# A change to a kernel

A Trainium2 kernel in raw Bass. Each change is traced through the code before it is run; then its result is given, and at the end why.

## The inputs

From the reference program:

~~~python
D_MODEL = 1024
BATCH = 1
SEQ = 1024
DEPTH = 1
DEC_BATCH = 8
DEC_SEQ = 4
PAST_LEN = 1024
PAGE_SIZE = 128
HEAD_DIM = 64
N_HEADS_A = D_MODEL // HEAD_DIM
D_ATTN = N_HEADS_A * HEAD_DIM
DILATED_BRANCHES = ((128, 1), (512, 4), (2048, 16))
MAX_WINDOW = max(w for w, _ in DILATED_BRANCHES)
BLK = 128
ATTN_SCALE = HEAD_DIM ** -0.5
N_BUCKETS = 32
MAX_EXACT = N_BUCKETS // 2
MAX_DISTANCE = MAX_WINDOW
SSM_HEAD_DIM = 64
N_HEADS_S = D_MODEL // SSM_HEAD_DIM
D_SSM = N_HEADS_S * SSM_HEAD_DIM
SSM_GROUPS = 2
D_STATE = 128
CONV_WIDTH = 4
CONV_DIM = D_SSM + 2 * SSM_GROUPS * D_STATE
SSD_CHUNK = 128
D_MIX = D_ATTN + D_SSM
D_IN_PROJ = 3 * D_ATTN + D_SSM + CONV_DIM + N_HEADS_S
D_FF = 4 * D_MODEL
EPS = 1e-6
kernel_name = 'hymba_dilated_ssd_decoder_step'
_drawn_inputs = setup_inputs
def setup_inputs(seed: int = 0) -> dict:
    key = jax.random.key(seed)
    ks = jax.random.split(key, 24)
    nrm = jax.random.normal
    win_buf = min(MAX_WINDOW, PAST_LEN)
    def gain(k, n):
        return 1.0 + 0.05 * nrm(k, (DEPTH, n), jnp.float32)
    dt0 = jnp.exp(jax.random.uniform(ks[12], (DEPTH, N_HEADS_S), jnp.float32, math.log(1e-3), math.log(1e-1)))
    return {
        'x_prompt': nrm(ks[0], (BATCH, SEQ, D_MODEL), jnp.float32),
        'x_sample': nrm(ks[1], (DEC_BATCH, DEC_SEQ, D_MODEL), jnp.float32),
        'cache_attn_k': nrm(ks[2], (DEPTH, DEC_BATCH, win_buf, N_HEADS_A, HEAD_DIM), jnp.float32),
        'cache_attn_v': nrm(ks[3], (DEPTH, DEC_BATCH, win_buf, N_HEADS_A, HEAD_DIM), jnp.float32),
        'state_conv': nrm(ks[4], (DEPTH, DEC_BATCH, CONV_WIDTH - 1, CONV_DIM), jnp.float32),
        'state_ssm': 0.1 * nrm(ks[5], (DEPTH, DEC_BATCH, N_HEADS_S, SSM_HEAD_DIM, D_STATE), jnp.float32),
        'norm_mix': gain(ks[6], D_MODEL),
        'w_in': nrm(ks[7], (DEPTH, D_MODEL, D_IN_PROJ), jnp.float32) * D_MODEL ** -0.5,
        'q_norm': gain(ks[8], HEAD_DIM),
        'k_norm': gain(ks[9], HEAD_DIM),
        'rel_bias': 0.5 * nrm(ks[10], (N_BUCKETS, N_HEADS_A), jnp.float32),
        'conv_w': nrm(ks[11], (DEPTH, CONV_WIDTH, CONV_DIM), jnp.float32) * CONV_WIDTH ** -0.5,
        'conv_b': 0.01 * nrm(ks[13], (DEPTH, CONV_DIM), jnp.float32),
        'dt_bias': dt0 + jnp.log(-jnp.expm1(-dt0)),
        'a_log': jnp.log(jax.random.uniform(ks[14], (DEPTH, N_HEADS_S), jnp.float32, 1.0, 16.0)),
        'd_skip': 1.0 + 0.1 * nrm(ks[15], (DEPTH, N_HEADS_S), jnp.float32),
        'ssm_norm': gain(ks[16], D_SSM),
        'w_out': nrm(ks[17], (DEPTH, D_MIX, D_MODEL), jnp.float32) * D_MIX ** -0.5,
        'norm_ffn': gain(ks[18], D_MODEL),
        'w_up': nrm(ks[19], (DEPTH, D_MODEL, D_FF), jnp.float32) * D_MODEL ** -0.5,
        'w_down': nrm(ks[20], (DEPTH, D_FF, D_MODEL), jnp.float32) * D_FF ** -0.5,
    }
def setup_inputs(seed=0):
    import zlib
    import numpy as np
    out = dict(_drawn_inputs(seed))
    spreads = {}
    factors = {'q_norm': 8.0, 'conv_b': 2.808}
    for name, (base, spread) in spreads.items():
        noise = np.random.default_rng([zlib.crc32(name.encode()), seed]).standard_normal(out[name].shape)
        drawn = base * np.exp(spread * noise) if base else spread * noise
        out[name] = jnp.asarray(drawn.astype(out[name].dtype))
    for name, factor in factors.items():
        out[name] = (out[name] * factor).astype(out[name].dtype)
    return out
~~~

## The kernel

This version passes the check below. Parts that the changes do not touch are left out, as marked.

~~~python
import math
from contextlib import ExitStack
from dataclasses import dataclass
import numpy as np
import concourse.bass as bass
from concourse import mybir
from concourse.alu_op_type import AluOpType as ALU
ACT = mybir.ActivationFunctionType
F32 = mybir.dt.float32
F32R = mybir.dt.float32r
AX = mybir.AxisListType.X
P = 128
D = 1024
KD = D // P
SEQ = 1024
NT = SEQ // P
NB_DEC, T_DEC = 8, 4
NS = NB_DEC * T_DEC
NTOK = SEQ + NS
NPAD = SEQ + P
PAST = 1024
HD = 64
NH = D // HD
NPAIR = NH // 2
XBC = 1536
NSTATE = 128
WIDTH = 4
DFF = 4 * D
EPS = 1e-6
QK_TILES, XBC_TILES, Z_TILES = 2 * KD, XBC // P, KD
# ... lines 31 to 34 left out
LMAX = PAST + T_DEC - 1
# ... lines 36 to 38 left out
NKEY = FAR + DENSE + T_DEC
VT = (FAR + DENSE) // P
NG = 3
TG = NTOK // NG
# ... lines 43 to 46 left out
C_IDENT, C_UPPER, C_LOWER, C_ONES, C_HEADONE = 0, P, 2 * P, 3 * P, 4 * P
C_UPPER_S, C_LOWER_S = 5 * P, 5 * P + NS
C_BMASK = C_LOWER_S + NS
C_BROW = C_BMASK + NB_DEC * NS
C_DIAG = C_BROW + NB_DEC
C_SEL = C_DIAG + D
C_END = C_SEL + T_DEC
def shape_constants():
    c = np.zeros((P, C_END), np.float32)
    r = np.arange(P)
    c[:, C_IDENT:C_IDENT + P] = np.eye(P)
    c[:, C_UPPER:C_UPPER + P] = r[:, None] <= r[None, :]
# ... lines 59 to 71 stand in the diff
    return c
def distance_constants():
    dist = LMAX - np.arange(LLEN)
    exact = NBUCKET // 2
    df = np.maximum(dist, 1).astype(np.float32)
    top = max(w for w, _ in BRANCHES)
    large = exact + (np.log(df / np.float32(exact)) / np.float32(math.log(top / exact))
                     * np.float32(NBUCKET - exact)).astype(np.int32)
    bucket = np.where(dist < exact, np.maximum(dist, 0), np.minimum(large, NBUCKET - 1))
    out = np.zeros((NBUCKET + 1, LLEN), np.float32)
    out[bucket, np.arange(LLEN)] = 1.0
    count = sum(((dist >= 0) & (dist <= w) & (dist % d == 0)).astype(np.int32) for w, d in BRANCHES)
    out[NBUCKET] = np.where(count > 0, np.log(np.maximum(count, 1)), NEG)
# ... lines 85 to 91 left out
        self.dram = dram
# ... lines 93 to 123 left out
    def c(self, start, width, rows=P):
        return self.const[0:rows, start:start + width]
# ... lines 126 to 131 left out
def skew_sample(kit, eng):
    dram = kit.dram
    table_of, rows = dram["table"].tensor, dram["bias_sample"].rearrange("(h t) c -> h t c", h=NH)
# ... lines 135 to 141 left out
class Ring:
    def __init__(self, kit, mem):
        def sb(n, d=F32):
            return mem.enter_context(kit.nc.sbuf_tensor(n, [P, 2, D], d))
        self.raw = sb("w_raw")
        self.hi, self.lo = (sb(n, F32R)[:].rearrange("p j (k m) -> p j k m", k=KD) for n in ("w_hi", "w_lo"))
        self.loaded = kit.sems("w_loaded", 2)
# ... lines 149 to 178 left out
V_ORDER = (0, 1, 3, 2)
DT_GROUP, V_PARTS = 2, 4
V_WIDTH = (VW, VW, VW + NH, VW)
NTT = NT + 1
def project(kit, small, ring, x_hi, x_lo, x_rinv, neg_a):
    nc, dram = kit.nc, kit.dram
# ... lines 185 to 188 left out
    with ExitStack() as mem:
        def sb(n, s, d=F32):
            return mem.enter_context(nc.sbuf_tensor(n, s, d))
# ... lines 192 to 211 left out
        acc = [mem.enter_context(nc.psum_tensor(f"proj_ps{j}", [P, 3 * 512], F32)) for j in range(2)]
# ... lines 213 to 220 left out
        dist_made, dist_copied, zeroed, q_scaled = (kit.sems(n) for n in ("dist_made", "dist_copied", "proj_zeroed",
# ... lines 222 to 233 left out
        with nc.Block() as block:
            @block.sync
            def _(sp):
# ... lines 237 to 271 left out
                for n, (o, t) in enumerate(items):
                    s, rows, g = n % 3, rows_of(t), V_ORDER[o]
# ... lines 274 to 345 left out
            def _(pe):
# ... lines 347 to 392 left out
                for g, (c, w) in enumerate(GROUPS):
# ... lines 394 to 396 left out
                    if g == 1:
                        for t in range(NTT):
                            rows = rows_of(t)
# ... lines 400 to 405 left out
                for n, (o, t) in enumerate(items):
                    rows, w = rows_of(t), V_WIDTH[o]
# ... lines 408 to 428 left out
            def _(act):
# ... lines 430 to 490 left out
                def keep_v(n):
                    o, t = items[n]
                    s, rows = n % 3, rows_of(t)
# ... lines 494 to 520 left out
            def _(dve):
# ... lines 522 to 569 left out
                def keep_dt(n):
                    t = items[n][1]
                    rows = rows_of(t)
# ... lines 573 to 608 left out
def weave(kit, block, opening, ring, x_hi, x_lo, x_rinv, neg_a):
    nc, dram = kit.nc, kit.dram
    score, piece = tick_table()
    FIRST, LAST = min(score), max(piece) + 2
    NX, NZ, BASE = XBC_TILES, Z_TILES, QK_TILES
    ND = NX + NZ
    UNITS = 3 * KD
# ... lines 616 to 629 left out
    total = sum(pe_cost(n) for n in range(FIRST, LAST + 1)) + 0.48 * UNITS * ND
# ... lines 631 to 677 left out
    with ExitStack() as mem:
        def sb(n, s, d=F32):
            return mem.enter_context(nc.sbuf_tensor(n, s, d))
# ... lines 681 to 692 left out
        half, th = sb("silu_half", [P, PRE]), sb("silu_tanh", [P, CONV])
        dta, cum_t = sb("ssd_dta", [P, NT, NH]), oT[:, 0:P]
        acc = mem.enter_context(nc.psum_tensor("dense_ps", [P, 3 * 512], F32))
        s_ps = mem.enter_context(nc.psum_tensor("att_s_ps", [P, 1024], F32))
        t_ps = [mem.enter_context(nc.psum_tensor(f"att_t_ps{j}", [P, 512], F32)) for j in range(2)]
# ... lines 698 to 760 left out
        def _(pool):
# ... lines 762 to 772 left out
            def keep_tail(d):
                pool.wait_ge(evicted, 3 * (d + 1))
                rows = pre[:, SEQ:PRE + T_DEC].rearrange("p (b t) -> p b t", b=NB_DEC + 1)
# ... lines 776 to 800 left out
        def _(pe):
# ... lines 802 to 861 left out
            steps = dta[:].rearrange("p n h -> p (n h)")
# ... lines 863 to 879 left out
        def _(dve):
# ... lines 881 to 911 left out
            def evict(d):
                dve.wait_ge(ring.made, BASE + d + 1)
                if d < NX:
# ... lines 915 to 918 left out
                    for g, (c, w) in enumerate(GROUPS):
                        wp = min(w, SEQ - c)
                        mv = dve.tensor_tensor(pre[:, WIDTH - 1 + c:WIDTH - 1 + c + wp], bank(acc, c, wp),
                                               x_rinv[:, c:c + wp], ALU.mult)
                        if wp < w:
                            mv = dve.tensor_tensor(sample(pre)[:, :, WIDTH - 1:],
# ... lines 925 to 985 left out
        def _(act):
# ... lines 987 to 1035 left out
            def store_feat(d):
                if d < NX:
                    rows = dram["xbc"][d * P:(d + 1) * P, :]
# ... lines 1039 to 1042 left out
                else:
                    rows = dram["z"][(d - NX) * P:(d - NX + 1) * P, :]
                    for g, (c, w) in enumerate(GROUPS if d == ND - 1 else ((0, NTOK),)):
                        act.wait_ge(activated, d + g + 1)
                        act.dma_start(rows[:, c:c + w], half[:, c:c + w]).then_inc(feat_stored, 16)
# ... lines 1048 to 1052 left out
            act.activation(cum_t, pv_ps[:, 3 * P:4 * P], ACT.Copy).then_inc(opening.sums_kept, 1)
            act.wait_ge(opening.sums_kept, 1)
            act.dma_start(dram["cum_rows"], cum_t).then_inc(opening.rows_stored, 16)
            act.activation(opening.cum[:].rearrange("p n h -> p (n h)"), pv_ps[:, 0:P], ACT.Copy).then_inc(opening.sums_kept, 1)
            act.activation(opening.decays[:].rearrange("p s n h -> p (s n h)"), pv_ps[:, 0:3 * P],
                           ACT.Exp).then_inc(opening.sums_kept, 1)
            for n in range(FIRST - 1, END + 1):
# ... lines 1060 to 1068 left out
                if n >= 0 and h < NH:
                    if n % TICKS == 1:
                        cast_k(h)
                        cast_q(h, slice(0, HD))
                    if n % TICKS == 2:
                        cast_q(h, slice(HD, P))
# ... lines 1075 to 1106 left out
class Opening:
    def __init__(self, kit, mem):
        def sb(n, s):
            return mem.enter_context(kit.nc.sbuf_tensor(n, s, F32))
# ... lines 1111 to 1116 stand in the diff
            return mem.enter_context(kit.nc.sbuf_tensor(n, s, F32))
# ... lines 1118 to 1123 stand in the diff
        sp.dma_start(self.w_raw[:, u % 2, :], dram["w_out"][o, :, s * D:(s + 1) * D]).then_inc(self.w_loaded[u % 2], 16)
    def load_a(self, sp, dram, k):
        sp.dma_start(self.stage[:, k % 3, 0:SEQ], dram["mix"][k * P:(k + 1) * P, :]).then_inc(self.a_loaded[k % 3], 16)
    def load(self, sp, dram):
# ... lines 1128 to 1133 stand in the diff
            self.load_a(sp, dram, k)
KP = 2
# ... lines 1136 to 1139 left out
def mixers(kit, block, opening, woven, ahead, skip, y_all, y_sums):
    nc, dram = kit.nc, kit.dram
    R = NH * T_DEC
# ... lines 1143 to 1145 left out
    with ExitStack() as mem:
        def sb(n, s, d=F32):
            return mem.enter_context(nc.sbuf_tensor(n, s, d))
        def ps(n, w):
            return mem.enter_context(nc.psum_tensor(n, [P, w], F32))
        dt, cum, decays = opening.dt, opening.cum, opening.decays
        zT, b_tok = sb("ssd_z", [P, KD, P]), sb("ssd_btok", [P, 2 * P])
        q_all, bias, bias_new = sb("sa_q", [P, NPAIR, NS]), sb("sa_bias", [R, NKEYS]), sb("sa_biasnew", [R, T_DEC])
        low, den, rden = sb("sa_min", [R, 1]), sb("sa_den", [R, 1]), sb("sa_rden", [P, 1])
        xdt, xw, xbc_odd = sb("ssd_xdt", [P, D]), sb("ssd_xw", [P, D]), sb("ssd_xbc1", [P, XBC_TILES, P])
# ... lines 1156 to 1159 left out
        y_even, cb, y_odd, mixm_odd = sb("ssd_y0", [P, D]), sb("ssd_cb", [P, 2, P]), sb("ssd_y1", [P, D]), sb("ssd_m1", [P, NH, P])
        mixm, xbc, y = (mixm_even, mixm_odd), (xbc_even, xbc_odd), (y_even, y_odd)
# ... lines 1162 to 1164 left out
        new_stack, state = sb("sa_vnew", [P, D], F32R), sb("ssd_state", [P, D])
        skipped, own = sb("ssd_skip", [P, KD, P]), sb("sa_own", [P, D])
        sq = skipped
        oT = ahead.oT
        x_ps, in_ps, off_ps = (ps(f"ssd_{n}", 512) for n in ("xturn", "in", "off"))
        s_ps = ps("sa_s", 1024)
        misc_ps, y_ps, t_ps = ps("ssd_misc", 512), ps("ssd_yturn", 512), ps("sa_t", 512)
        OUT = 448
        mixed = Mixed()
        loaded, rows_loaded = kit.sems("ssd_loaded", 2), kit.sems("ssd_rows", 2)
        z_loaded = kit.sems("ssd_zloaded")
        (zeroed, x_turned, bcb_made, x_kept, xdt_made, xw_made, btok_kept, cb_masked,
         seg_low, seg_exp, mix_made, in_made, off_made, y_scaled, y_summed, y_turned, skip_made, y_skipped,
# ... lines 1178 to 1191 left out
        mixed.k_used, mixed.in_made, mixed.y_turned, mixed.mix_made = k_used, in_made, y_turned, mix_made
# ... lines 1193 to 1196 left out
        def heads(ap):
            return ap.rearrange("p (h c) -> p h c", c=HD)
        def per_head(ap, w=HD):
            return ap.unsqueeze(2).broadcast_to([P, ap.shape[1], w])
        def half(g):
# ... lines 1202 to 1277 left out
        def _(pe):
# ... lines 1279 to 1301 left out
            def sample_values(b, t):
# ... lines 1303 to 1314 left out
                first, second = (high_by_low, stacked) if t == VT - 1 else (stacked, high_by_low)
# ... lines 1316 to 1441 left out
        def _(pool):
            def place(b):
                if b:
                    pool.wait_ge(k_used, KB * b)
                for h in range(2):
                    if b or h:
                        pool.wait_ge(placed, 2 * b + h)
                    rows = q_diag[h * HD:(h + 1) * HD]
# ... lines 1450 to 1473 left out
            def sum_squares(n):
                by_group = sq[:].rearrange("p (g f) t -> p g f t", g=2)
# ... lines 1476 to 1602 left out
        def _(dve):
# ... lines 1604 to 1682 left out
            def keep_out(b):
                dve.wait_ge(gathered, b + 1)
                dve.tensor_copy(oT[:, :, b * T_DEC:(b + 1) * T_DEC],
                                t_ps[:, OUT:OUT + KD * T_DEC].rearrange("p (f t) -> p f t", f=KD)).then_inc(o_kept, 1)
# ... lines 1687 to 1733 left out
def outward(kit, block, mixed, ahead, spent, neg_a, skip, gain, gain_ffn, h, y_sums):
    nc, dram = kit.nc, kit.dram
    sums, sq = y_sums[:, 0, :], y_sums[:, 1, :]
    QS = KD * KD
    PIECES = [7 + KD * (i // 3) + (0, 3, 6)[i % 3] for i in range(2 * NB_DEC)]
    OFF_AT = {q: i // 2 for i, q in enumerate(PIECES) if i % 2 == 0}
    STATE_AT = {q: i // 2 for i, q in enumerate(PIECES) if i % 2 == 1}
# ... lines 1741 to 1743 left out
    with ExitStack() as mem:
        def sb(n, s, d=F32):
            return mem.enter_context(nc.sbuf_tensor(n, s, d))
        w_raw, stage, oT, xbc, zT, dt = ahead.w_raw, ahead.stage, ahead.oT, ahead.xbc, ahead.zT, ahead.dt
        with ExitStack() as early:
# ... lines 1749 to 1761 stand in the diff
        yT = h[:, :, SEQ:NTOK]
# ... lines 1763 to 1772 stand in the diff
        with ExitStack() as early:
            in_ps, off_ps = (early.enter_context(nc.psum_tensor(f"ss_{n}", [P, D], F32)) for n in ("in", "off"))
# ... lines 1775 to 1781 stand in the diff
        x_loaded, part_stored = kit.sems("wo_x", 3), kit.sems("part_stored", 3)
        a_hi_made, a_lo_made, as_made, a_used, b_used = (kit.sems(f"mix_{n}") for n in ("hi", "lo", "sample", "used", "bused"))
# ... lines 1784 to 1786 left out
        ys_squared, ys_summed, ys_floored, ys_rooted, ys_scaled, ys_hi, ys_lo = (kit.sems(f"ys_{n}") for n in (
# ... lines 1788 to 1790 left out
        (dta_made, x_turned, bc_made, sums_made, kept, cb_masked, steps_made, seg_made, seg_exp, mix_made, xdt_made,
         xw_made, in_made, in_kept, zeroed, owned, off_made, off_summed, state_made, total_made, total_exp, decayed,
         updated, y_turned, finish) = (kit.sems(f"ss_{n}") for n in (
             "dta_done", "xturned", "bc", "sums", "kept", "cbm", "stepsd", "segd", "sege", "mixd", "xdtd", "xwd",
             "ind", "ink", "zero", "owned", "offd", "offs", "std", "totm", "tote", "dec", "upd", "yturned", "finish"))
        x_hi_made, x_lo_made = kit.sems("ffn_xhi"), kit.sems("ffn_xlo")
        ffn_summed, ffn_rooted, ffn_inverted, eps_set = (kit.sems(f"ffn_{n}") for n in ("summed", "rooted", "inverted", "eps"))
        retired = kit.retired
        spent.close()
        kit.open_part(primed=True)
        f_loaded, f_hi_made, f_split, f_used = (kit.sems(f"wf_{n}", 2) for n in ("loaded", "hi", "split", "used"))
        up_made, relued, r_squared, r_hi_made, r_split = (kit.sems(f"ff_{n}", 2) for n in ("up", "relu", "sq", "hi", "split"))
        down_made, f_added, y_stored = kit.sems("ff_down", 2), kit.sems("ff_added", 2), kit.sems("ff_stored")
        acc = [acc_b, acc_a]
# ... lines 1805 to 1812 stand in the diff
                    body(i, n)
                for n in range(2):
# ... lines 1815 to 1818 left out
        def _(pool):
            skip_x, sum_squares = mixed.pool_tail
            pool.wait_ge(mixed.k_used, mixed.scores)
            for u in range(2 * KD):
# ... lines 1823 to 1828 left out
                elif u >= 2:
# ... lines 1830 to 1854 left out
        def _(sp):
# ... lines 1856 to 1867 left out
            def load_state(b):
                if b >= 3:
                    sp.wait_ge(state_stored[b % 3], 16 * (b // 3))
                sp.dma_start(state[:, b % 3, :], dram["state_in"][b]).then_inc(state_loaded[b % 3], 16)
            for k in range(3, KD):
                sp.wait_ge(a_lo_made, k - 2)
                ahead.load_a(sp, dram, k)
                if k == 4:
                    sp.wait_ge(mixed.gated, mixed.chunks)
                    sp.wait_ge(mixed.in_made, 2 * mixed.chunks)
# ... lines 1878 to 1881 left out
            for q in range(QS):
# ... lines 1883 to 1888 left out
                if q - 5 in STATE_AT and STATE_AT[q - 5] + 3 < NB_DEC:
                    load_state(STATE_AT[q - 5] + 3)
# ... lines 1891 to 1917 left out
        def _(pe):
# ... lines 1919 to 1931 left out
                if k == KD - 1 and o < KD - 1 and NG - 1 in groups:
                    mm.then_inc(w_used, 1)
# ... lines 1934 to 1947 stand in the diff
                    pe.wait_ge(updated, b)
# ... lines 1949 to 1957 stand in the diff
            pe.wait_ge(mixed.y_summed, 2 * mixed.chunks)
            pe.wait_ge(mixed.state_summed, 2 * mixed.chunks)
# ... lines 1960 to 1967 left out
                if k == 5:
                    norm_sums(last)
# ... lines 1970 to 1992 stand in the diff
                else:
                    if q == 0:
                        pe.wait_ge(as_made, 2)
                    step(q, (2,))
                if q == KD:
# ... lines 1998 to 2006 stand in the diff
                if q in STATE_AT:
# ... lines 2008 to 2016 stand in the diff
                pe.wait_ge(w_split, u + 1)
                for k in range(KD):
# ... lines 2019 to 2027 left out
                                           stop=(k == KD - 1 and wt is w_lo))
                return mm
# ... lines 2030 to 2040 stand in the diff
            pe.wait_ge(ys_lo, 1)
# ... lines 2042 to 2047 left out
            def chunk(i, first):
                for f in range(FT):
# ... lines 2050 to 2059 left out
                    for k in range(KD):
                        if first and f == 0:
                            pe.wait_ge(x_lo_made, k + 1)
                            if k == KD - 3:
                                pe.wait_ge(summed, KD - 1)
                                for c, w in GROUPS:
                                    mm = pe.matmul(bank(acc[1], c, w), kit.c(C_ONES, P), sums[:, c:c + w],
# ... lines 2067 to 2096 left out
        def _(act):
            def cast_a(k):
                act.wait_ge(a_loaded[k % 3], 16 * (k // 3 + 1))
                act.activation(m_hi[:, k, 0:SEQ], stage[:, k % 3, 0:SEQ], ACT.Copy).then_inc(a_hi_made, 1)
            square = mixed.act_tail
            act.wait_ge(mixed.k_used, mixed.scores)
            act.wait_ge(mixed.in_made, 2 * mixed.chunks - 2)
            act.wait_ge(mixed.mix_made, 4 * mixed.chunks)
# ... lines 2105 to 2114 left out
            act.wait_ge(mixed.o_kept, NB_DEC)
            act.activation(m_hi[:, :, SEQ:NTOK], oT[:], ACT.Copy).then_inc(as_made, 1)
# ... lines 2117 to 2138 stand in the diff
                act.wait_ge(a_used, k + 1)
                act.wait_ge(y_scaled, k + 1)
                act.activation(m_hi[:, k, 0:SEQ], h[:, k, 0:SEQ], ACT.Copy).then_inc(b_hi_made, 1)
            for k in range(KD):
                cast_b(k)
                if k == 3:
                    act.wait_ge(finish, 5)
                    act.activation(sq_s[:], yT, ACT.Square).then_inc(ys_squared, 1)
            act.wait_ge(ys_floored, 2)
            act.activation(root_s[:], root_s[:], ACT.Sqrt).then_inc(ys_rooted, 1)
            act.wait_ge(ys_scaled, 1)
            act.activation(m_hi[:, :, SEQ:NTOK], yT, ACT.Copy).then_inc(ys_hi, 1)
            for j in range(3):
                act.wait_ge(state_stored[j], 16 * len(range(j, NB_DEC, 3)))
# ... lines 2153 to 2157 left out
            def cast_x(k):
                act.wait_ge(b_used, k + 1)
                act.activation(m_hi[:, k, :], h[:, k, :], ACT.Copy, scale=gain_ffn[:, k:k + 1]).then_inc(x_hi_made, 1)
# ... lines 2161 to 2169 left out
            act.activation(grouped(rinv), in_banks(acc[1]), ACT.Sqrt, bias=eps[:], scale=1.0 / D).then_inc(ffn_rooted, 1)
            act.wait_ge(kit.primed, kit.primes)
            with act.Fori(0, NFC) as i:
                for f in range(FT):
# ... lines 2174 to 2181 left out
                    act.activation(r_hi[:, f, :], r_sq[:, j, :], ACT.Copy).then_inc(r_hi_made[j], 1)
# ... lines 2183 to 2189 left out
        def _(dve):
# ... lines 2191 to 2198 left out
            def evict(o):
# ... lines 2200 to 2204 left out
                for c, w in GROUPS:
                    dve.tensor_tensor(stage[:, o % 3, c:c + w], stage[:, o % 3, c:c + w], bank(acc_a, c, w),
                                      ALU.add).then_inc(half_evicted, 1)
            def own_rows(b):
                if b >= 2:
                    dve.wait_ge(state_made, b - 1)
                if b == 0:
# ... lines 2212 to 2231 stand in the diff
                dve.wait_ge(decayed, b + 1)
                dve.tensor_tensor(state[:, b % 3, :], state[:, b % 3, :], in_ps[:], ALU.add).then_inc(updated, 1)
            def scale(k):
                dve.wait_ge(y_rooted, k // (KD // 2) + 1)
                dve.scalar_tensor_tensor(out=h[:, k, 0:SEQ], in0=h[:, k, 0:SEQ], scalar=gain[:, k:k + 1],
# ... lines 2237 to 2252 left out
            split_a(6)
            split_a(7)
# ... lines 2255 to 2307 stand in the diff
                                      ALU.add).then_inc(finish, 1)
                    dve.wait_ge(finish, 4)
# ... lines 2310 to 2315 stand in the diff
                              ALU.add).then_inc(ys_floored, 1)
            dve.wait_ge(ys_floored, 1)
            dve.reciprocal(root_s[:], root_s[:]).then_inc(ys_floored, 1)
            dve.wait_ge(ys_rooted, 1)
            for k in range(KD):
                mv = dve.scalar_tensor_tensor(out=h[:, k, SEQ:NTOK], in0=h[:, k, SEQ:NTOK], scalar=gain[:, k:k + 1],
                                              in1=root_s[:, k // (KD // 2), :], op0=ALU.mult, op1=ALU.mult)
            mv.then_inc(ys_scaled, 1)
            dve.wait_ge(ys_hi, 1)
            dve.tensor_tensor(m_lo[:, :, SEQ:NTOK], yT, m_hi[:, :, SEQ:NTOK].bitcast(F32),
                              ALU.subtract).then_inc(ys_lo, 1)
            def add_square(o):
# ... lines 2328 to 2330 left out
                dve.tensor_tensor(sums, sums, sq, ALU.add).then_inc(summed, 1)
            def add_part(o):
# ... lines 2333 to 2337 left out
                dve.tensor_tensor(grouped(h[:, o, :]), grouped(h[:, o, :]), in_banks(acc_of(o)),
                                  ALU.add).then_inc(added, 1)
# ... lines 2340 to 2358 left out
            with dve.Fori(0, NFC) as i:
# ... lines 2360 to 2369 left out
                for o in range(KD):
# ... lines 2371 to 2374 left out
                    dve.tensor_tensor(grouped(h[:, o, :]), grouped(h[:, o, :]), in_banks(acc[j]), ALU.add).then_inc(f_added[j], 1)
# ... lines 2376 to 2379 left out
def build(nc, dram):
    with ExitStack() as stack:
        kit = Kit(nc, stack, dram)
# ... lines 2383 to 2401 left out
        ahead = Ahead(kit, stack, ahead_sems)
        second = kit.open_part()
# ... lines 2404 to 2414 left out
def lay_out(a):
    f = {k: np.asarray(v) for k, v in a.items()}
    w_in = f["w_in"][0]
    q, k, v, z, xbc, dt = np.split(w_in, [D, 2 * D, 3 * D, 4 * D, 4 * D + XBC], axis=1)
# ... lines 2419 to 2457 left out
    arrays, dram = {}, {}
    for name, a in lay_out(inputs).items():
        arrays[f"in_{name}"] = a
        dram[name] = nc.dram_tensor(f"in_{name}", a.shape, F32, kind="ExternalInput").ap()
    for name, shape in _OUTS.items():
        dram[name] = nc.dram_tensor(f"out_{name}", shape, F32, kind="ExternalOutput").ap()
    for name, shape in _SCRATCH.items():
        dram[name] = nc.dram_tensor(f"tmp_{name}", shape, F32).ap()
# ... lines 2466 to 2482 left out
    return tuple(np.ascontiguousarray(o) for o in outs)
~~~

## The check

Each version is built for the chip and then run in the instruction-level simulator with its race detector on. The run must end, and the outputs must be finite and agree with the reference within bounds. A version can fail by a data race, a semaphore race, a deadlock, NaN or inf, wrong values, a read of memory that it has not written, or a refusal by the build. The simulator fills memory that was never written with NaN and refuses most reads of bytes that still belong to an earlier tile.

## Change 1, to the kernel above

~~~diff
--- before.py
+++ after.py
@@ -59,13 +59,13 @@
     c[:, C_LOWER:C_LOWER + P] = r[:, None] > r[None, :]
     c[:, C_ONES:C_ONES + P] = 1.0
     c[:, C_HEADONE:C_HEADONE + P] = r[:, None] // HD == r[None, :] // HD
-    s = np.arange(NS)
-    same = s[:, None] // T_DEC == s[None, :] // T_DEC
-    c[:NS, C_UPPER_S:C_UPPER_S + NS] = same & (s[:, None] <= s[None, :])
-    c[:NS, C_LOWER_S:C_LOWER_S + NS] = same & (s[:, None] > s[None, :])
+    s, rs = np.arange(NS), r % NS
+    same = rs[:, None] // T_DEC == s[None, :] // T_DEC
+    c[:, C_UPPER_S:C_UPPER_S + NS] = same & (rs[:, None] <= s[None, :])
+    c[:, C_LOWER_S:C_LOWER_S + NS] = same & (rs[:, None] > s[None, :])
     for b in range(NB_DEC):
         c[:, C_BMASK + b * NS:C_BMASK + (b + 1) * NS] = (s // T_DEC == b)[None, :]
-        c[:NS, C_BROW + b] = s // T_DEC == b
+        c[:, C_BROW + b] = rs // T_DEC == b
     ht = r % (NH * T_DEC)
     c[:, C_DIAG:C_DIAG + D] = ht[:, None] // T_DEC == np.arange(D)[None, :] // HD
     c[:, C_SEL:C_SEL + T_DEC] = ht[:, None] % T_DEC == np.arange(T_DEC)[None, :]
@@ -1111,6 +1111,9 @@
         self.dt, self.cum, self.decays = sb("ssd_dt", [P, NT, NH]), sb("ssd_cum", [P, NT, NH]), sb("ssd_decays", [P, 3, NT, NH])
         self.dt_loaded, self.dta_made, self.sums_made, self.sums_kept, self.rows_stored = (
             kit.sems(f"ssd_{n}") for n in ("dtloaded", "dtadone", "sums", "sumskept", "rowsstored"))
+QUARTERS = P // NS
+HQ = NH // QUARTERS
+WQ = HQ * HD
 class Ahead:
     def __init__(self, kit, mem, sems):
         def sb(n, s):
@@ -1118,6 +1121,7 @@
         self.w_raw, self.stage = sb("wo_raw", [P, 2, D]), sb("stage", [P, 3, NTOK])
         self.oT = sb("sa_oT", [P, NPAIR, NS])
         self.xbc, self.zT, self.dt = sb("ss_xbc", [P, XBC_TILES, NS]), sb("ss_z", [P, KD, NS]), sb("ss_dt", [NS, NH])
+        self.dt_quarters = sb("ss_dt4", [P, HQ])
         self.w_loaded, self.a_loaded, self.loaded = sems
     def load_w(self, sp, dram, u):
         o, s = u % KD, u // KD
@@ -1128,6 +1132,9 @@
         sp.dma_start(self.xbc[:], dram["xbc"][:, SEQ:NTOK].rearrange("(f p) t -> p f t", p=P)).then_inc(self.loaded, 16)
         sp.dma_start(self.zT[:], dram["z"][:, SEQ:NTOK].rearrange("(f p) t -> p f t", p=P)).then_inc(self.loaded, 16)
         sp.dma_start(self.dt[:], dram["dt"][SEQ:NTOK, :]).then_inc(self.loaded, 16)
+        for j in range(QUARTERS):
+            sp.dma_start(self.dt_quarters[j * NS:(j + 1) * NS, :],
+                         dram["dt"][SEQ:NTOK, j * HQ:(j + 1) * HQ]).then_inc(self.loaded, 16)
         for k in range(2):
             self.load_w(sp, dram, k)
         for k in range(3):
@@ -1749,13 +1756,14 @@
             def sb(n, s, d=F32):
                 return early.enter_context(nc.sbuf_tensor(n, s, d))
             state = sb("ss_state", [P, 3, D])
-            x_tok, xdt, xw = sb("ss_x", [NS, D]), sb("ss_xdt", [NS, D]), sb("ss_xw", [NS, D])
+            x_tok, xdt, xw = sb("ss_x", [P, WQ]), sb("ss_xdt", [P, WQ]), sb("ss_xw", [P, WQ])
         def sb(n, s, d=F32):
             return mem.enter_context(nc.sbuf_tensor(n, s, d))
         r_hi, r_sq = sb("r_hi", [P, FT, NTOK], F32R), sb("r_sq", [P, 2, NTOK])
-        off_sum, eps, root_s = sb("ss_offsum", [NS, D]), sb("ffn_eps", [P, 1]), sb("ys_root", [P, 2, NS])
-        decays, dta = sb("ss_decays", [NS, 2, NH]), sb("ss_dta", [NS, NH])
-        total, c_own = sb("ss_total", [P, 2, NH]), sb("ss_cown", [P, 2, 2, NS])
+        eps, root_s = sb("ffn_eps", [P, 1]), sb("ys_root", [P, 2, NS])
+        decays, dta, dta_own = sb("ss_decays", [P, 2, HQ]), sb("ss_dta", [NS, NH]), sb("ss_dtaown", [NS, NB_DEC, NH])
+        total, c_own = sb("ss_total", [P, NB_DEC, NH]), sb("ss_cown", [P, 2, 2, NS])
+        steps, y, skipped = sb("ss_steps", [NS, NH, NS]), sb("ss_y", [P, WQ]), sb("ss_skip", [P, KD, NS])
         w_hi, w_lo = sb("wo_hi", [P, 2, KD, P], F32R), sb("wo_lo", [P, 2, KD, P], F32R)
         m_split = sb("mix_split", [P, KD, 2, NTOK], F32R)
         m_hi, m_lo = m_split[:, :, 0, :], m_split[:, :, 1, :]
@@ -1763,10 +1771,8 @@
         with ExitStack() as early:
             def sb(n, s, d=F32):
                 return early.enter_context(nc.sbuf_tensor(n, s, d))
-            sq_s, b_tok, cb = sb("ys_sq", [P, KD, NS]), sb("ss_btok", [NS, 2 * P]), sb("ss_cb", [NS, 2, NS])
-            steps, mixm = sb("ss_steps", [NS, NH, NS]), sb("ss_m", [NS, NH, NS])
-            y, skipped = sb("ss_y", [NS, D]), sb("ss_skip", [P, KD, NS])
-            b_own, row_own = sb("ss_bown", [NS, 2, 2 * P]), sb("ss_rown", [NS, 2, P])
+            sq_s, b_tok, cb = sb("ys_sq", [P, KD, NS]), sb("ss_btok", [P, P]), sb("ss_cb", [P, NS])
+            b_own, mixm = sb("ss_bown", [P, 2, P]), sb("ss_m", [P, HQ, NS])
         r_lo = mem.enter_context(nc.sbuf_tensor("r_lo", [P, FT, NTOK], F32R))
         relu = stage[:, 0:2, :]
         acc_a = mem.enter_context(nc.psum_tensor("wo_psa", [P, 3 * 512], F32))
@@ -1775,7 +1781,7 @@
             misc_ps = early.enter_context(nc.psum_tensor("ss_misc", [P, 512], F32))
         acc_b = mem.enter_context(nc.psum_tensor("wo_psb", [P, 3 * 512], F32))
         ys_ps = mem.enter_context(nc.psum_tensor("ys_ps", [P, 512], F32))
-        TOTAL = 384
+        TOTAL = 512
         def acc_of(o):
             return acc_a if o % 2 else acc_b
         w_loaded, a_loaded, loaded = ahead.w_loaded, ahead.a_loaded, ahead.loaded
@@ -1805,8 +1811,12 @@
         rinv = y_sums[:, 1, :]
         def heads(ap):
             return ap.rearrange("p (h c) -> p h c", h=NH)
-        def per_head(ap, rows, w=HD):
-            return ap.unsqueeze(2).broadcast_to([rows, NH, w])
+        def per_head(ap, rows, w=HD, n=NH):
+            return ap.unsqueeze(2).broadcast_to([rows, n, w])
+        def quarter(j):
+            return slice(j * NS, (j + 1) * NS)
+        def quarter_heads(ap):
+            return ap.rearrange("p (h c) -> p h c", h=HQ)
         def further_tiles(eng, body):
             with eng.Fori(0, NFC - 1) as i:
                 for n in range(2, 2 * FT):
@@ -1934,14 +1944,11 @@
             def carried(b):
                 pe.wait_ge(owned, b + 1)
                 pe.wait_ge(state_loaded[b % 3], 16 * (b // 3 + 1))
-                if b:
-                    pe.wait_ge(off_summed, b)
-                    pe.wait_ge(total_exp, b)
-                pe.matmul(misc_ps[:, TOTAL:TOTAL + NH], row_own[:, b % 2, :], dta[:], start=True,
-                          stop=True).then_inc(total_made, 1)
-                for g in range(2):
-                    mm = pe.matmul(off_ps[0:NS, g * 512:(g + 1) * 512], c_own[:, b % 2, g, :],
-                                   state[:, b % 3, g * 512:(g + 1) * 512], start=True, stop=True)
+                if b == 0:
+                    pe.wait_ge(seg_exp, 1)
+                for j in range(QUARTERS):
+                    mm = pe.matmul(off_ps[quarter(j), 0:WQ], c_own[:, b % 2, j // 2, :],
+                                   state[:, b % 3, j * WQ:(j + 1) * WQ], start=(b == 0), stop=(b == NB_DEC - 1))
                 mm.then_inc(off_made, 1)
             def grown(b):
                 if b:
@@ -1949,9 +1956,10 @@
                 else:
                     pe.wait_ge(in_kept, 1)
                     pe.wait_ge(xw_made, 1)
-                for g in range(2):
-                    mm = pe.matmul(in_ps[:, g * 512:(g + 1) * 512], b_own[:, b % 2, g * P:(g + 1) * P],
-                                   xw[:, g * 512:(g + 1) * 512], start=True, stop=True)
+                    pe.wait_ge(total_exp, 1)
+                for j in range(QUARTERS):
+                    mm = pe.matmul(in_ps[:, j * WQ:(j + 1) * WQ], b_own[quarter(j), b % 2, :], xw[quarter(j), :],
+                                   start=True, stop=True)
                 mm.then_inc(state_made, 1)
             turn_y, sample_gather, norm_sums = mixed.pe_tail
             last = mixed.chunks - 1
@@ -1970,23 +1978,31 @@
             pe.wait_ge(mixed.y_skipped, 2 * mixed.chunks)
             pe.wait_ge(mixed.o_kept, NB_DEC)
             pe.wait_ge(mixed.norm_kept, mixed.chunks)
-            pe.wait_ge(loaded, 48)
-            for f in range(KD):
-                mm = pe.transpose(in_ps[0:NS, f * P:(f + 1) * P], xbc[:, f, :], kit.c(C_IDENT, P))
+            pe.wait_ge(loaded, 112)
+            for half in range(2):
+                for j in range(QUARTERS):
+                    mm = pe.matmul(in_ps[quarter(j), half * P:(half + 1) * P], xbc[:, 2 * j + half, :], kit.c(C_IDENT, P),
+                                   start=True, stop=True)
             mm.then_inc(x_turned, 1)
-            for g in range(2):
-                pe.transpose(misc_ps[0:NS, g * P:(g + 1) * P], xbc[:, KD + g, :], kit.c(C_IDENT, P))
-            for g in range(2):
-                mm = pe.matmul(misc_ps[0:NS, 2 * P + g * NS:2 * P + (g + 1) * NS], xbc[:, KD + g, :],
-                               xbc[:, KD + 2 + g, :], start=True, stop=True)
+            for j in range(QUARTERS):
+                pe.matmul(misc_ps[quarter(j), 0:P], xbc[:, KD + j // 2, :], kit.c(C_IDENT, P), start=True, stop=True)
+            for j in range(QUARTERS):
+                mm = pe.matmul(misc_ps[quarter(j), P:P + NS], xbc[:, KD + j // 2, :], xbc[:, KD + 2 + j // 2, :],
+                               start=True, stop=True)
             mm.then_inc(bc_made, 1)
             pe.wait_ge(dta_made, 1)
             for s, m in enumerate((C_UPPER_S, C_LOWER_S)):
-                mm = pe.matmul(off_ps[0:NS, 512 + s * NH:512 + (s + 1) * NH], kit.c(m, NS, NS), dta[:], start=True, stop=True)
+                for j in range(QUARTERS):
+                    mm = pe.matmul(off_ps[quarter(j), 512 + s * HQ:512 + (s + 1) * HQ], kit.c(m, NS, NS),
+                                   dta[:, j * HQ:(j + 1) * HQ], start=True, stop=True)
             mm.then_inc(sums_made, 1)
-            pe.wait_ge(steps_made, 1)
-            pe.matmul(off_ps[0:NS, 0:512], kit.c(C_LOWER_S, NS, NS), steps[:].rearrange("p h t -> p (h t)"),
-                      start=True, stop=True).then_inc(seg_made, 1)
+            pe.wait_ge(steps_made, 2)
+            for j in range(QUARTERS):
+                mm = pe.matmul(off_ps[quarter(j), 0:HQ * NS], kit.c(C_LOWER_S, NS, NS),
+                               steps[:, j * HQ:(j + 1) * HQ, :].rearrange("p h t -> p (h t)"), start=True, stop=True)
+            mm.then_inc(seg_made, 1)
+            pe.matmul(in_ps[:, TOTAL:TOTAL + NB_DEC * NH], kit.c(C_ONES, P, NS), dta_own[:].rearrange("p b h -> p (b h)"),
+                      start=True, stop=True).then_inc(total_made, 1)
             for q in range(QS):
                 if q >= KD:
                     step(q)
@@ -1998,9 +2014,10 @@
                     pe.wait_ge(mix_made, 1)
                     pe.wait_ge(xdt_made, 1)
                     pe.wait_ge(kept, 3)
-                    for f in range(NH):
-                        mm = pe.matmul(in_ps[0:NS, f * HD:(f + 1) * HD], mixm[:, f, :], xdt[:, f * HD:(f + 1) * HD],
-                                       start=True, stop=True)
+                    for f in range(HQ):
+                        for j in range(QUARTERS):
+                            mm = pe.matmul(in_ps[quarter(j), f * HD:(f + 1) * HD], mixm[quarter(j), f, :],
+                                           xdt[quarter(j), f * HD:(f + 1) * HD], start=True, stop=True)
                     mm.then_inc(in_made, 1)
                 if q in OFF_AT:
                     carried(OFF_AT[q])
@@ -2008,9 +2025,11 @@
                     grown(STATE_AT[q])
                 if q == TURN_AT:
                     pe.wait_ge(finish, 3)
-                    pe.wait_ge(total_exp, NB_DEC)
-                    for f in range(KD):
-                        mm = pe.transpose(misc_ps[:, f * NS:(f + 1) * NS], y[:, f * P:(f + 1) * P], kit.c(C_IDENT, NS, NS))
+                    for half in range(2):
+                        for j in range(QUARTERS):
+                            f = 2 * j + half
+                            mm = pe.matmul(misc_ps[:, f * NS:(f + 1) * NS], y[quarter(j), half * P:(half + 1) * P],
+                                           kit.c(C_IDENT + j * NS, NS)[quarter(j), :], start=True, stop=True)
                     mm.then_inc(y_turned, 1)
             def products(o, groups):
                 u = KD + o
@@ -2030,11 +2049,9 @@
             pe.wait_ge(finish, 4)
             pe.wait_ge(updated, NB_DEC)
             products(0, (0, 1))
-            pe.wait_ge(ys_squared, 1)
-            for f in range(KD):
-                g = f // (KD // 2)
-                mm = pe.matmul(ys_ps[:, g * NS:(g + 1) * NS], kit.c(C_ONES, P), sq_s[:, f, :],
-                               start=(f % (KD // 2) == 0), stop=(f % (KD // 2) == KD // 2 - 1))
+            pe.wait_ge(ys_squared, 3)
+            for g in range(2):
+                mm = pe.matmul(ys_ps[:, g * NS:(g + 1) * NS], kit.c(C_ONES, P), sq_s[:, g * (KD // 2), :], start=True, stop=True)
             mm.then_inc(ys_summed, 1)
             pe.wait_ge(half_evicted, 3 * KD)
             products(1, (0, 1))
@@ -2117,22 +2134,18 @@
             cast_a(6)
             cast_a(7)
             act.wait_ge(x_turned, 1)
-            act.activation(x_tok[:], in_ps[0:NS, :], ACT.Copy).then_inc(kept, 1)
+            act.activation(x_tok[:], in_ps[:, 0:WQ], ACT.Copy).then_inc(kept, 1)
             act.wait_ge(sums_made, 1)
-            act.activation(decays[:].rearrange("p s h -> p (s h)"), off_ps[0:NS, 512:512 + 2 * NH], ACT.Exp).then_inc(kept, 1)
+            act.activation(decays[:].rearrange("p s h -> p (s h)"), off_ps[:, 512:512 + 2 * HQ], ACT.Exp).then_inc(kept, 1)
             act.wait_ge(seg_made, 1)
-            act.activation(mixm[:].rearrange("p h t -> p (h t)"), off_ps[0:NS, 0:512], ACT.Exp).then_inc(seg_exp, 1)
+            act.activation(mixm[:].rearrange("p h t -> p (h t)"), off_ps[:, 0:HQ * NS], ACT.Exp).then_inc(seg_exp, 1)
             act.wait_ge(bc_made, 1)
-            act.activation(b_tok[:], misc_ps[0:NS, 0:2 * P], ACT.Copy).then_inc(kept, 1)
+            act.activation(b_tok[:], misc_ps[:, 0:P], ACT.Copy).then_inc(kept, 1)
+            act.wait_ge(total_made, 1)
+            act.activation(total[:].rearrange("p b h -> p (b h)"), in_ps[:, TOTAL:TOTAL + NB_DEC * NH], ACT.Exp).then_inc(total_exp, 1)
             for g in range(2):
                 act.activation(y_sums[:, g, 0:SEQ], y_sums[:, g, 0:SEQ], ACT.Sqrt).then_inc(y_rooted, 1)
             for b in range(NB_DEC):
-                act.wait_ge(total_made, b + 1)
-                if b >= 2:
-                    act.wait_ge(decayed, b - 1)
-                if b == 0:
-                    act.wait_ge(cb_masked, 1)
-                act.activation(total[:, b % 2, :], misc_ps[:, TOTAL:TOTAL + NH], ACT.Exp).then_inc(total_exp, 1)
                 act.wait_ge(updated, b + 1)
                 act.dma_start(dram["ssm_s"][b], state[:, b % 3, :]).then_inc(state_stored[b % 3], 16)
             def cast_b(k):
@@ -2212,20 +2225,12 @@
                     dve.wait_ge(kept, 3)
                 dve.tensor_tensor(c_own[:, b % 2], xbc[:, KD + 2:KD + 4, :],
                                   kit.c(C_BMASK + b * NS, NS).unsqueeze(1).broadcast_to([P, 2, NS]), ALU.mult)
-                own = kit.c(C_BROW + b, 1, NS)
-                dve.tensor_tensor(b_own[:, b % 2, :], b_tok[:], own.broadcast_to([NS, 2 * P]), ALU.mult)
-                dve.tensor_tensor(row_own[:, b % 2, :], kit.c(C_ONES, P, NS), own.broadcast_to([NS, P]),
+                dve.tensor_tensor(b_own[:, b % 2, :], b_tok[:], kit.c(C_BROW + b, 1).broadcast_to([P, P]),
                                   ALU.mult).then_inc(owned, 1)
-            def take_off(b):
+            def decay(b):
+                dve.wait_ge(total_exp, 1)
                 dve.wait_ge(off_made, b + 1)
-                if b == 0:
-                    dve.wait_ge(zeroed, 1)
-                else:
-                    dve.wait_ge(off_summed, b)
-                dve.tensor_tensor(off_sum[:], off_sum[:], off_ps[0:NS, :], ALU.add).then_inc(off_summed, 1)
-            def decay(b):
-                dve.wait_ge(total_exp, b + 1)
-                dve.tensor_tensor(heads(state[:, b % 3, :]), heads(state[:, b % 3, :]), per_head(total[:, b % 2, :], P),
+                dve.tensor_tensor(heads(state[:, b % 3, :]), heads(state[:, b % 3, :]), per_head(total[:, b, :], P),
                                   ALU.mult).then_inc(decayed, 1)
             def update(b):
                 dve.wait_ge(state_made, b + 1)
@@ -2255,53 +2260,51 @@
             keep_norm(last)
             dve.wait_ge(as_made, 1)
             dve.tensor_tensor(m_lo[:, :, SEQ:NTOK], oT[:], m_hi[:, :, SEQ:NTOK].bitcast(F32), ALU.subtract).then_inc(as_made, 1)
-            dve.memset(off_sum[:], 0.0).then_inc(zeroed, 1)
             dve.memset(eps[:], EPS).then_inc(eps_set, 1)
-            dve.wait_ge(loaded, 48)
+            dve.wait_ge(loaded, 112)
             dve.tensor_tensor(dta[:], dt[:], neg_a[0:NS, :], ALU.mult).then_inc(dta_made, 1)
             dve.wait_ge(dta_made, 1)
             dve.tensor_tensor(steps[:], kit.c(C_UPPER_S, NS, NS).unsqueeze(1).broadcast_to([NS, NH, NS]),
                               per_head(dta[:], NS, NS), ALU.mult).then_inc(steps_made, 1)
+            dve.tensor_tensor(dta_own[:], dta[:].unsqueeze(1).broadcast_to([NS, NB_DEC, NH]),
+                              per_head(kit.c(C_BROW, NB_DEC, NS), NS, NH, NB_DEC), ALU.mult).then_inc(steps_made, 1)
             dve.wait_ge(kept, 2)
-            dve.tensor_tensor(heads(xdt[:]), heads(x_tok[:]), per_head(dt[:], NS), ALU.mult).then_inc(xdt_made, 1)
+            dve.tensor_tensor(quarter_heads(xdt[:]), quarter_heads(x_tok[:]), per_head(ahead.dt_quarters[:], P, HD, HQ),
+                              ALU.mult).then_inc(xdt_made, 1)
             dve.wait_ge(kept, 3)
-            dve.tensor_tensor(cb[:], misc_ps[0:NS, 2 * P:2 * P + 2 * NS].rearrange("p (g t) -> p g t", g=2),
-                              kit.c(C_UPPER_S, NS, NS).unsqueeze(1).broadcast_to([NS, 2, NS]),
-                              ALU.mult).then_inc(cb_masked, 1)
+            dve.tensor_tensor(cb[:], misc_ps[:, P:P + NS], kit.c(C_UPPER_S, NS), ALU.mult).then_inc(cb_masked, 1)
             dve.wait_ge(cb_masked, 1)
             dve.wait_ge(seg_exp, 1)
-            for g in range(2):
-                mv = dve.tensor_tensor(mixm[:, g * NH // 2:(g + 1) * NH // 2, :], mixm[:, g * NH // 2:(g + 1) * NH // 2, :],
-                                       cb[:, g, :].unsqueeze(1).broadcast_to([NS, NH // 2, NS]), ALU.mult)
-            mv.then_inc(mix_made, 1)
+            dve.tensor_tensor(mixm[:], mixm[:], cb[:].unsqueeze(1).broadcast_to([P, HQ, NS]), ALU.mult).then_inc(mix_made, 1)
             dve.wait_ge(xdt_made, 1)
-            dve.tensor_tensor(heads(xw[:]), heads(xdt[:]), per_head(decays[:, 1, :], NS), ALU.mult).then_inc(xw_made, 1)
+            dve.tensor_tensor(quarter_heads(xw[:]), quarter_heads(xdt[:]), per_head(decays[:, 1, :], P, HD, HQ),
+                              ALU.mult).then_inc(xw_made, 1)
             own_rows(0)
             for q in range(KD - 1, QS):
                 if q % KD == KD - 1 and q < QS - 1:
                     evict(q // KD)
                 if q == KD:
                     dve.wait_ge(in_made, 1)
-                    dve.tensor_copy(y[:], in_ps[0:NS, :]).then_inc(in_kept, 1)
+                    dve.tensor_copy(y[:], in_ps[:, 0:WQ]).then_inc(in_kept, 1)
                     dve.tensor_tensor(skipped[:], xbc[:, 0:KD, :], skip[:].unsqueeze(2).broadcast_to([P, KD, NS]),
                                       ALU.mult)
                 if q in SCALE_AT:
                     scale(SCALE_AT[q])
                 if q in OFF_AT:
                     b = OFF_AT[q]
-                    take_off(b)
                     if b + 1 < NB_DEC:
                         own_rows(b + 1)
                     decay(b)
                 if q in STATE_AT:
                     update(STATE_AT[q])
                 if q == max(STATE_AT):
-                    dve.wait_ge(off_summed, NB_DEC)
-                    dve.tensor_tensor(heads(off_sum[:]), heads(off_sum[:]), per_head(decays[:, 0, :], NS),
+                    dve.wait_ge(off_made, NB_DEC)
+                    dve.wait_ge(in_made, 1)
+                    dve.tensor_tensor(quarter_heads(xdt[:]), quarter_heads(off_ps[:, 0:WQ]), per_head(decays[:, 0, :], P, HD, HQ),
                                       ALU.mult).then_inc(finish, 1)
                     dve.wait_ge(finish, 1)
                     dve.wait_ge(in_kept, 1)
-                    dve.tensor_tensor(y[:], y[:], off_sum[:], ALU.add).then_inc(finish, 2)
+                    dve.tensor_tensor(y[:], y[:], xdt[:], ALU.add).then_inc(finish, 2)
                 if q == TURN_AT:
                     dve.wait_ge(y_turned, 1)
                     dve.tensor_tensor(yT, misc_ps[:, 0:KD * NS].rearrange("p (f t) -> p f t", f=KD), skipped[:],
@@ -2310,6 +2313,12 @@
                     dve.tensor_tensor(yT, yT, zT[:], ALU.mult).then_inc(finish, 1)
             for k in range(KD):
                 split_b(k)
+                if k == 4:
+                    by_group = sq_s[:].rearrange("p (g f) t -> p g f t", g=2)
+                    dve.wait_ge(ys_squared, 1)
+                    dve.tensor_tensor(by_group[:, :, 0:2], by_group[:, :, 0:2], by_group[:, :, 2:4], ALU.add).then_inc(ys_squared, 1)
+                    dve.wait_ge(ys_squared, 2)
+                    dve.tensor_tensor(by_group[:, :, 0], by_group[:, :, 0], by_group[:, :, 1], ALU.add).then_inc(ys_squared, 1)
             evict(KD - 1)
             dve.wait_ge(ys_summed, 1)
             dve.tensor_scalar(root_s[:].rearrange("p g t -> p (g t)"), ys_ps[:, 0:2 * NS], 2.0 / D, EPS, ALU.mult,
~~~

### Trace

1. Hunks in order.
   - Constants: `C_UPPER_S`, `C_LOWER_S` and `C_BROW` are filled on all 128 rows by `r % NS`.
   - `Opening`/`Ahead`: QUARTERS=4, HQ=4, WQ=256; `dt_quarters` [128,4]; four more DMAs on `loaded`.
   - Buffers: x_tok/xdt/xw become [128,256]; `off_sum` and `row_own` go; `dta_own` and an eight-batch `total` come; steps, y and skipped move to `mem`; b_tok, cb, b_own and mixm shrink.
   - TOTAL 384→512, now in `in_ps`.
   - Helpers: `per_head(n=)`, `quarter`, `quarter_heads`.
   - PE: `carried`, `grown`, turns, sums, seg, total, mix product, y turn, norm sum.
   - ACT: one total Exp. DVE: `take_off` gone, finish reads `off_ps`, squares are folded.

2. Constants. For rows 0..31, rs=r, so the old 32-row readers see the same values. Row 37 has rs=5 and repeats row 5. `kit.c(C_UPPER_S, NS)` is [128,32] and matches `misc_ps[:, P:P + NS]`. The maths agrees.

3. Loads. Old count: xbc, zT, dt = 48. Four more give 48+64=112, and both printed waits read 112. Full multiples are waited for, so intermediate values do not matter. Quarter j takes dt columns 4j..4j+3 into rows 32j..32j+31, which covers all 128 rows of `dt_quarters` before `xdt`. Whether a left-out line also waits on `loaded` is not visible.

4. Space. Lasting growth per partition: off_sum −4096, steps +2048, y +1024, skipped +1024, total +384, dta_own +512, decays −96, dt4 +16: about +916 B. The early scopes shrink. FT, NFC and the mixer buffers are partly left out, so neither the total nor the overlay of moved `w_hi`/`m_split` on mixer buffers can be formed. The casts keep their printed waits (`mixed.k_used`, `mixed.in_made`, `mixed.mix_made`).

5. PSUM banks. acc_a 3, in_ps 2, off_ps 2, misc_ps 1 make 8. x turn: `in_ps[quarter(j), half * P:...]`, columns 0..255, bank 0. TOTAL 512..639 is in_ps bank 1. Could PE write the total while ACT copies x? The banks differ, so there is no collision. Sums use off_ps 512..519 (bank 1), seg uses off_ps 0..127 (bank 0), so ACT's decay Exp may overlap seg. bc uses misc 0..159, read by ACT at `bc_made` and by DVE after `kept` 3.

6. Does the turn put the right features in each quarter? f=2j+half and tiles 2j, 2j+1 are heads 4j..4j+3, which is quarter j. Group j//2 equals head//8. Outputs start at 0/32/64/96, legal column tiles; M=32, N=128. mixm row s in quarter j, head f multiplies xdt of the same quarter, and `cb` carries B_g(s)·C_g(t) masked s<=t. Shapes agree: [32,32] by [32,64] into `in_ps[quarter(j), f*64:...]`.

7. Accumulation in `carried`. b=0: `start=True` for each j, on quadrants 0..3 of off_ps bank 0. Could quarter 1's start clear quarter 0's bits? The Trainium skill's PSUM page states that `first_mm` clears the bank × the quadrants written, and groups in different quadrants are independent. b=1..6 add, b=7 stops. c_own is zero off batch b, so the sum equals the old off_sum. The seg data in that bank is protected by `pe.wait_ge(seg_exp, 1)`. Nothing else printed writes bank 0 between b=0 and b=7. PE no longer needs `off_summed`, because it overwrites nothing unread.

8. Slot reuse. PIECES run 7,10,13,15,18,21,...: off0 at 7, state0 at 10, off1 at 13, state1 at 15, off2 at 18. On DVE at off1, `own_rows(2)` waits `state_made` 1, that is `grown(0)`, which PE issues after `carried(0)`. Matmuls complete in program order, so slot 0 of both c_own and b_own is free. Last: off7, no own_rows; `decay(7)` waits `off_made` 8. State is read by `carried(b)` before `decay(b)` through `off_made`. `updated` still follows `decayed`.

9. Cycle hunt. PE before q=0 needs `loaded`, `dta_made`, `steps_made` 2; DVE gives the last two before any wait on `kept`. ACT takes x_turned, sums, seg, bc, total in PE's issue order (bc is earlier). DVE own_rows(0) needs kept 3, available. q=7: carried(0) needs owned 1. DVE decay(0) needs off_made 1 and total_exp 1. PE q=8 gives in_made, DVE q=8 in_kept, then grown(0). No cycle appears.

10. Removed waits. ACT's `cb_masked` guarded misc against a total read there; the total now lives in in_ps. `decayed` guarded two total slots; there are eight now. `grown(0)` overwrites in_ps 0..1023 and waits `in_kept` (bank 0) and the new `total_exp` (bank 1). At TURN_AT the misc write follows finish 3, by which time the DVE read of cb is complete, and b_tok's copy is covered by `kept` 3.

11. Finish. `xdt` is overwritten from off_ps: PE's last read of xdt is covered by `dve.wait_ge(in_made, 1)`, and DVE's own read of it for xw by `xw_made`, which `grown(0)` waits for before it gives the `state_made` that `update` waits for. All 256 columns of all four quadrants were written by `carried`. finish goes 1, 3, 4, 5 as before. One PSUM input per instruction.

12. Row tiles. `grown` multiplies `b_own[quarter(j), ...]` (K=32 at rows 0/32/64/96) into all 128 partitions; j=0,1 share in_ps bank 0, j=2,3 bank 1. The y turn puts four row tiles into misc. The skill's PSUM page says TensorE writes from different row tiles into one bank × quadrant can collide on silicon; no wait separates them. The columns are disjoint, so no byte is written twice, and both issue from one queue whose matmuls start and complete in program order. The mix product is diagonal (row j, column j), so quadrants differ. The printed code leaves this hazard open for the chip; whether the simulator raises it as a conflict is not shown.

13. y turn values. lhsT `y[quarter(j), half*128:...]` [32,128], rhs `kit.c(C_IDENT + j * NS, NS)[quarter(j), :]` is the 32×32 diagonal block, output column block f=2j+half. Correct, and finite.

14. Norm. sq_s tiles: by_group 0,1 += 2,3, then 0 += 1; `ys_squared` goes 1 (ACT), 2, 3, each step waited. DVE does this at k=4, after ACT's k=3 square which needs finish 5, already given. PE reads tiles 0 and 4 at 3, with single start/stop groups. acc_b and ys_ps overlay in/off banks only after finish 4 and updated 8.

15. `total`: ones[32,128] by dta_own [32, 8·16] gives each batch's sum on every partition, Exp'd once; decay reads `total[:, b, :]`. `zeroed` and `off_summed` become idle names.

16. Weighing. No wrong value, missing increment or unwritten read appears. The riskiest new access is `grown`'s row-tiled writes to shared banks, real on hardware but ordered on one queue with disjoint columns; the left-out buffer overlay comes next. For readers of in_ps, `pe.wait_ge(total_exp, 1)` closes the new overwrite. The forecast leans to a pass, with a bank conflict as the main alternative.

Verdict before the run: it passes the check (chance of passing: 62 in 100).

### Result

The version failed with a data race.

~~~text
PsumBankConflict: PSUM bank conflict (core 0): PE WRITE(ss_in) and the earlier PE WRITE(ss_in) both use PSUM bank 3, partitions 0-31, and nothing orders them: the earlier instruction is PE instruction #5816 and engine PE is only synchronized with PE instructions through #5797. PSUM collision: two Tensor Engine matmuls from different row tiles (stationary operands at SBUF partitions 0 and 32, tiling mode 32x128) write the same PSUM bank quadrant (partitions 0-127 and 0-127) without ordering. The PE array runs different row tiles of one tiling mode concurrently; on trn2 this is NRT error 1004 (PSUM_COLLISION) at 4 or more fp32 columns per matmul and silently wrong sums at 1-2 columns.
Prior Instruction I-14211 :  PE Matmult wait:S[ss_tote0]>=1 out=[dt.float32@ss_in_set:[[1024, 128], [1, 256]]] in=[dt.float32@ss_xw_set:[[256, 32], [1, 256]], dt.float32@ss_bown_set:[[256, 32], [1, 128]]] start_tensor_calc=True stop_tensor_calc=True tile_size=(32, 128) tile_position=(0, 0) 
Current Instruction I-14212 :  PE Matmult out=[dt.float32@ss_in_set+256:[[1024, 128], [1, 256]]] in=[dt.float32@ss_xw_set+8192:[[256, 32], [1, 256]], dt.float32@ss_bown_set+8192:[[256, 32], [1, 128]]] start_tensor_calc=True stop_tensor_calc=True tile_size=(32, 128) tile_position=(32, 0) 
~~~

## Why change 1 failed

Another version passed the same check. Against the failing version:

~~~diff
--- before.py
+++ after.py
@@ -1950,14 +1950,16 @@
                     mm = pe.matmul(off_ps[quarter(j), 0:WQ], c_own[:, b % 2, j // 2, :],
                                    state[:, b % 3, j * WQ:(j + 1) * WQ], start=(b == 0), stop=(b == NB_DEC - 1))
                 mm.then_inc(off_made, 1)
-            def grown(b):
-                if b:
+            def grown(b, second):
+                if second:
+                    pe.wait_ge(state_made, 2 * b + 1)
+                elif b:
                     pe.wait_ge(updated, b)
                 else:
                     pe.wait_ge(in_kept, 1)
                     pe.wait_ge(xw_made, 1)
                     pe.wait_ge(total_exp, 1)
-                for j in range(QUARTERS):
+                for j in (second, 2 + second):
                     mm = pe.matmul(in_ps[:, j * WQ:(j + 1) * WQ], b_own[quarter(j), b % 2, :], xw[quarter(j), :],
                                    start=True, stop=True)
                 mm.then_inc(state_made, 1)
@@ -2022,14 +2024,13 @@
                 if q in OFF_AT:
                     carried(OFF_AT[q])
                 if q in STATE_AT:
-                    grown(STATE_AT[q])
+                    grown(STATE_AT[q], 0)
+                if q - 1 in STATE_AT:
+                    grown(STATE_AT[q - 1], 1)
                 if q == TURN_AT:
                     pe.wait_ge(finish, 3)
                     for half in range(2):
-                        for j in range(QUARTERS):
-                            f = 2 * j + half
-                            mm = pe.matmul(misc_ps[:, f * NS:(f + 1) * NS], y[quarter(j), half * P:(half + 1) * P],
-                                           kit.c(C_IDENT + j * NS, NS)[quarter(j), :], start=True, stop=True)
+                        mm = pe.transpose(misc_ps[:, half * P:(half + 1) * P], y[:, half * P:(half + 1) * P], kit.c(C_IDENT, P))
                     mm.then_inc(y_turned, 1)
             def products(o, groups):
                 u = KD + o
@@ -2220,7 +2221,7 @@
                                       ALU.add).then_inc(half_evicted, 1)
             def own_rows(b):
                 if b >= 2:
-                    dve.wait_ge(state_made, b - 1)
+                    dve.wait_ge(state_made, 2 * (b - 1))
                 if b == 0:
                     dve.wait_ge(kept, 3)
                 dve.tensor_tensor(c_own[:, b % 2], xbc[:, KD + 2:KD + 4, :],
@@ -2233,7 +2234,7 @@
                 dve.tensor_tensor(heads(state[:, b % 3, :]), heads(state[:, b % 3, :]), per_head(total[:, b, :], P),
                                   ALU.mult).then_inc(decayed, 1)
             def update(b):
-                dve.wait_ge(state_made, b + 1)
+                dve.wait_ge(state_made, 2 * (b + 1))
                 dve.wait_ge(decayed, b + 1)
                 dve.tensor_tensor(state[:, b % 3, :], state[:, b % 3, :], in_ps[:], ALU.add).then_inc(updated, 1)
             def scale(k):
@@ -2307,8 +2308,10 @@
                     dve.tensor_tensor(y[:], y[:], xdt[:], ALU.add).then_inc(finish, 2)
                 if q == TURN_AT:
                     dve.wait_ge(y_turned, 1)
-                    dve.tensor_tensor(yT, misc_ps[:, 0:KD * NS].rearrange("p (f t) -> p f t", f=KD), skipped[:],
-                                      ALU.add).then_inc(finish, 1)
+                    for half in range(2):
+                        mv = dve.tensor_tensor(yT[:, half:KD:2, :], misc_ps[:, half * P:(half + 1) * P].rearrange("p (j t) -> p j t", j=QUARTERS),
+                                               skipped[:, half:KD:2, :], ALU.add)
+                    mv.then_inc(finish, 1)
                     dve.wait_ge(finish, 4)
                     dve.tensor_tensor(yT, yT, zT[:], ALU.mult).then_inc(finish, 1)
             for k in range(KD):
~~~

The fault is in `grown`. Its loop `for j in range(QUARTERS)` takes the stationary operand `b_own[quarter(j), b % 2, :]` from SBUF partitions 0, 32, 64 and 96. Each trip is therefore a different row tile with K=32.

The output `in_ps[:, j * WQ:(j + 1) * WQ]` spans all 128 partitions and 256 fp32 columns. Two trips fill one 512-column bank: j=0 and j=1 share one, j=2 and j=3 the next. I-14211 has `tile_position=(0, 0)` and I-14212 has `tile_position=(32, 0)`. Both write `ss_in` in bank 3, and nothing waits between them. Disjoint columns do not help, because the clash is per bank and quadrant.

The repair issues `for j in (second, 2 + second)`, so each call writes two different banks. The second call first waits for `pe.wait_ge(state_made, 2 * b + 1)`, which is the completion of the first pair. The waits in `own_rows` and `update` are doubled to match. This is a real cure.

The rule is stated both by the message and by the Trainium skill's PSUM page: two row tiles of one tiling mode may not write one bank × quadrant at the same time. Both give error 1004 at four or more fp32 columns, so a chip would be harmed too.

The trace in hindsight. Step 12 found the place and then discounted it. It quoted `b_own[quarter(j), ...]`, saw j=0,1 share a bank, and noted that "no wait separates them". It then leaned on disjoint columns and on matmuls that "start and complete in program order".

Neither is protection. The skill's TensorE page says row tiles run concurrently, with starts about 4 ns apart, even though starts and ends stay in order. Its PSUM page counts this very pairing as a collision. With 256 columns and all four quadrants written, the hazard was there on every run. Step 16 did name it the riskiest new access, but it discounted it again as "ordered on one queue with disjoint columns" and leaned to a pass; it should have forecast a failure.

Step 12's second place, the y turn, also put four row tiles into the single bank of `misc_ps`. That is likely a second conflict, not run. The passing version does not have it: `pe.transpose(misc_ps[:, half * P:(half + 1) * P], y[:, half * P:(half + 1) * P], kit.c(C_IDENT, P))` uses all 128 rows at once.

Step 4's sum is also wrong: its terms add up to +816 B, not +916 B.

To carry over. When a change splits a matmul's contraction over partition offsets 0, 32, 64 and 96, list the bank and quadrants each row tile writes. Two different row tiles of one tiling mode in one bank × quadrant need a completion wait or an explicit drain between them, whatever their columns or issue order.
